# Hybrid transformer step: FFN, differential attention beside gated convolution, FFN

A Trainium2 kernel in Tile, and a series of changes to it. Each change is traced through the code, then its result is given.

The kernel keeps 1104 tokens in three column groups and runs one feed-forward block, a mixer and a second feed-forward block; each fp32 weight is split into a high and a low float32r tile, so a product takes three matmuls. The mixer first projects queries, keys and values and spills them. It then runs a convolution phase: `conv_chunk` is a generator that yields nine times per chunk, and between yields the loop issues deferred DMAs from `due` and at most one stage of the paged sample attention. Prompt attention and the output projection follow in pools of their own. Tile derives the semaphores from accesses and slots; `in_turn` orders matmuls behind earlier PE work, and during the convolution phase every `dma` on the sync queue is kept in program order.

## The inputs

The reference program's inputs, by name, type and shape:

~~~text
x_prompt: float32 [1, 1024, 1024]
x_sample: float32 [8, 8, 1024]
cache_k: float32 [1, 80, 128, 4, 2, 64]
cache_v: float32 [1, 80, 128, 4, 128]
state_conv: float32 [1, 8, 2, 512]
page_table: int32 [8, 8]
meta_tokens: float32 [16, 1024]
ffn1_pre_g: float32 [1, 1024]
ffn1_w_gate: float32 [1, 1024, 2816]
ffn1_w_up: float32 [1, 1024, 2816]
ffn1_w_down: float32 [1, 2816, 1024]
ffn1_post_g: float32 [1, 1024]
mix_pre_g: float32 [1, 1024]
w_in: float32 [1, 1024, 3072]
lambda_q1: float32 [1, 64]
lambda_k1: float32 [1, 64]
lambda_q2: float32 [1, 64]
lambda_k2: float32 [1, 64]
subln_g: float32 [1, 128]
conv_w: float32 [1, 3, 512]
w_out: float32 [1, 1024, 1024]
mix_post_g: float32 [1, 1024]
ffn2_pre_g: float32 [1, 1024]
ffn2_w_gate: float32 [1, 1024, 2816]
ffn2_w_up: float32 [1, 1024, 2816]
ffn2_w_down: float32 [1, 2816, 1024]
ffn2_post_g: float32 [1, 1024]
~~~

## The kernel

This version passes the check below.

~~~python
import math
from contextlib import ExitStack
import concourse.bass as bass
import concourse.tile as tile
from concourse import mybir
from concourse._compat import with_exitstack
F32 = mybir.dt.float32
F32R = mybir.dt.float32r
I32 = mybir.dt.int32
AF = mybir.ActivationFunctionType
ALU = mybir.AluOpType
AX = mybir.AxisListType
P = 128
D = 1024
C = D // P
N_META, SEQ = 16, 1024
TP = N_META + SEQ
DB, DT = 8, 8
TS = DB * DT
T = TP + TS
TG = [(0, 384), (384, 768), (768, 1104)]
H, DH, DV = 4, 64, 128
FF = 2816
NF = FF // P
BLOCKS = [2] * 11
PAGE, NPG = 128, 8
LAMBDA_INIT = 0.8 - 0.6 * math.exp(-0.0)
RMS_EPS, SUBLN_EPS = 1e-6, 1e-5
BW = 1104
K_ID, K_OND, K_ONV, K_MASK, K_MNEW, K_E, K_SEL, K_SGN = 0, 128, 256, 384, 896, 1536, 1568, 1600
K_W = 1602
@with_exitstack
def hybrid_step(ctx: ExitStack, tc: tile.TileContext, ins, outs, n_pool):
    nc = tc.nc
    pool = lambda name, bufs, space=None: ctx.enter_context(
        tc.tile_pool(name=name, bufs=bufs, **({"space": space} if space else {})))
    const = pool("const", 1)
    tmp = pool("tmp", 3)
    small = pool("small", 3)
    yp = pool("yp", 1)
    hs = pool("hs", 5)
    rawp = pool("raw", 2)
    dram = pool("dram", 1, bass.MemoryType.DRAM)
    def enter_pool(name, space=bass.MemoryType.SB):
        guard = tc.tile_pool(name=name, bufs=1, space=space, reuse_waits="tile")
        return guard, guard.__enter__()
    def enter_psum(name, **banks):
        guard, p = enter_pool(name, bass.MemoryType.PSUM)
        return guard, (p, banks)
    def leave(*guards):
        for g in guards:
            g.__exit__(None, None, None)
    MIX_BANKS = {"qk": 3, "fl": 2, "po": 2, "op": 1}
    MIX = {"qk": 9, "p": 6, "at": 5, "w": 4}
    FFN_BANKS = {"mm": 4, "dn": 3, "st": 1}
    ps_guard, psum = enter_psum("ps_in", **FFN_BANKS)
    act_guard, act = enter_pool("act_in")
    w_guard, wp = enter_pool("w_in")
    sync = nc.sync
    in_order, last_dma = [False], [None]
    def dma(dst, src):
        got = sync.dma_start(dst, src)
        last_dma[0] = got.ins
        return tc.keep_in_program_order(got) if in_order[0] else got
    uid = [0]
    def nm(s):
        uid[0] += 1
        return f"{s}_{uid[0]}"
    def work(dt=F32):
        return hs.tile([P, BW], dt, tag="hs", name=nm("w"))
    def raw_tile(n=1024):
        return rawp.tile([P, BW], F32, tag="raw", name=nm("raw"))[:, :n]
    W_BUFS = [10]
    def w_tile():
        return wp.tile([P, 1024], F32R, tag="w", name=nm("w"), bufs=W_BUFS[0])
    def bank(tag):
        p, banks = psum
        return p.tile([P, 512], F32, tag=tag, name=nm(tag), bufs=banks[tag])
    cst = const.tile([P, K_W], F32, name="cst")
    sync.dma_start(cst, ins["consts"])
    ident = cst[:, K_ID:K_ID + P]
    onesD = cst[:, K_OND:K_OND + P]
    onesV = cst[:, K_ONV:K_ONV + P]
    gains = const.tile([P, 6, C], F32, name="gains")
    sync.dma_start(gains, ins["gains"])
    misc = const.tile([P, 13], F32, name="misc")
    sync.dma_start(misc, ins["misc"])
    lamv = tmp.tile([P, 4, DH], F32, tag="q", name="lamv", bufs=1)
    sync.dma_start(lamv, ins["lams"].to_broadcast([P, 4, DH]))
    pt = const.tile([1, DB * NPG], I32, name="pt")
    sync.dma_start(pt, ins["page_table"])
    G_F1PRE, G_F1POST, G_MPRE, G_MPOST, G_F2PRE, G_F2POST = range(6)
    for g in (G_F1POST, G_F2POST):
        nc.vector.tensor_scalar(gains[:, g, :], gains[:, g, :], 0.5, None, op0=ALU.mult)
    one = const.tile([1, 1], F32, name="one")
    nc.vector.memset(one, 1.0)
    sub_g = const.tile([P, 1], F32, name="sub_g")
    nc.vector.tensor_scalar(sub_g, misc[:, 12:13], 1.0 - LAMBDA_INIT, None, op0=ALU.mult)
    eps_r = const.tile([P, 1], F32, name="eps_r")
    nc.vector.memset(eps_r, RMS_EPS)
    eps_s = const.tile([P, 1], F32, name="eps_s")
    nc.vector.memset(eps_s, SUBLN_EPS)
    lt = tmp.tile([P, 2, DH], F32, tag="r", name="lt", bufs=2)
    nc.vector.tensor_tensor(lt, lamv[:, 0::2, :], lamv[:, 1::2, :], op=ALU.mult)
    ls = const.tile([P, 2], F32, name="ls")
    nc.vector.tensor_reduce(ls, lt, op=ALU.add, axis=AX.X)
    nc.scalar.activation(ls, ls, AF.Exp)
    lr = const.tile([P, 2], F32, name="lr")
    nc.vector.memset(lr[:, 0:1], 1.0)
    nc.vector.scalar_tensor_tensor(lr[:, 1:2], ls[:, 1:2], -LAMBDA_INIT, ls[:, 0:1],
                                   op0=ALU.add, op1=ALU.subtract)
    sgn = const.tile([P, 1], F32, name="sgn")
    nc.vector.scalar_tensor_tensor(sgn, cst[:, K_SGN + 1:K_SGN + 2], lr[:, 1:2],
                                   cst[:, K_SGN:K_SGN + 1], op0=ALU.mult, op1=ALU.add)
    x_spill = [dram.tile([P, C, b - a], F32, name=f"x_spill{i}") for i, (a, b) in enumerate(TG)]
    x_mid = [dram.tile([P, C, b - a], F32, name=f"x_mid{i}") for i, (a, b) in enumerate(TG)]
    qk_spill = dram.tile([8, P, 2, TP], F32, name="qk_spill")
    v_spill = dram.tile([H, P, 2, 9, DV], F32, name="v_spill")
    part_spill = [dram.tile([P, C, b - a], F32, name=f"part_spill{i}") for i, (a, b) in enumerate(TG)]
    oc_spill = dram.tile([8, P, T], F32, name="oc_spill")
    def split_unit(src, low_on):
        hi, lo = w_tile(), w_tile()
        raw = raw_tile()
        dma(raw, src)
        nc.scalar.activation(hi, raw, AF.Copy)
        low_on.tensor_tensor(lo, raw, hi.bitcast(F32), op=ALU.subtract)
        return hi, lo
    last_pe = [None]
    def three(ps, lh, ll, rh, rl, first, last):
        nc.tensor.matmul(ps, lh, rh, start=first, stop=False)
        nc.tensor.matmul(ps, lh, rl, start=False, stop=False)
        last_pe[0] = nc.tensor.matmul(ps, ll, rh, start=False, stop=last).ins
    def in_turn(f, *args):
        with tc.issue_after(last_pe[0]):
            return f(*args)
    TMP = {"q": 1, "r": 2, "sq": 2, "ss": 3, "xr": 4}
    def temp(tag, n):
        return tmp.tile([P, 384], F32, tag=tag, name=nm(tag), bufs=TMP[tag])[:, :n]
    def rsqrt(r, ss_ps, n, eps_t, eps, load=True, on=nc.vector):
        q = temp("q", n)
        if load:
            tc.keep_in_program_order(nc.scalar.preload_act_table_set("natural_log_exp_and_others"))
        nc.scalar.activation(q, ss_ps, AF.Ln, bias=eps_t)
        nc.scalar.activation(r, q, AF.Exp, scale=-0.5)
        nc.scalar.activation(q, r, AF.Square)
        nc.vector.scalar_tensor_tensor(q, ss_ps, eps, q, op0=ALU.add, op1=ALU.mult)
        on.tensor_scalar(q, q, -0.5, 1.5, op0=ALU.mult, op1=ALU.add)
        on.tensor_tensor(r, r, q, op=ALU.mult)
        return r
    def sq_add(ss, src, first, n, on):
        if first:
            nc.scalar.activation(ss, src, AF.Square)
        else:
            s = temp("sq", n)
            nc.scalar.activation(s, src, AF.Square)
            on.tensor_tensor(ss, ss, s, op=ALU.add)
    def mean_r(r, ss, n):
        ps = bank("st")[:, :n]
        nc.tensor.matmul(ps, onesD, ss, start=True, stop=True)
        return rsqrt(r, ps, n, eps_r, RMS_EPS)
    def norm_r(i, ss):
        n = TG[i][1] - TG[i][0]
        return mean_r(const.tile([P, n], F32, tag=f"R{i}", name=nm("R"), bufs=1), ss, n)
    def act_tiles(i):
        n = TG[i][1] - TG[i][0]
        return (act.tile([P, C, n], F32R, tag=f"ah{i}", name=nm("ah")),
                act.tile([P, C, n], F32R, tag=f"al{i}", name=nm("al")))
    def y_tile(i):
        return yp.tile([P, C, TG[i][1] - TG[i][0]], F32, tag=f"y{i}", name=nm("y"))
    def split_gain(ah, al, x, c, g):
        gc = gains[:, g, c:c + 1]
        nc.scalar.activation(ah[:, c, :], x, AF.Copy, scale=gc)
        nc.vector.scalar_tensor_tensor(al[:, c, :], x, gc, ah[:, c, :].bitcast(F32), op0=ALU.mult, op1=ALU.subtract)
    AD = [1, 1, 0, 1, 1, 0, 1, 0]
    SQ = [1, 1, 0, 0, 0, 0, 0, 0]
    def junction(i, y, ss, res, g_post, g_pre, dst):
        n = TG[i][1] - TG[i][0]
        if g_pre is None:
            xr = act.tile([P, C, n], F32, tag=f"ah{i}", name=nm("xr"), bufs=1)
            sync.dma_start(xr, res)
            xs = [xr[:, c, :] for c in range(C)]
        else:
            xs = [temp("xr", n) for _ in range(C)]
            for c in range(C):
                sync.dma_start(xs[c], res[:, c, :])
        r = mean_r(temp("r", n), ss, n)
        if g_pre is not None:
            ss2 = temp("ss", n)
            ah, al = act_tiles(i)
        for c in range(C):
            x = y[:, c, :]
            nc.vector.scalar_tensor_tensor(x, x, gains[:, g_post, c:c + 1], r, op0=ALU.mult, op1=ALU.mult)
            (nc.gpsimd if g_pre is not None or AD[c] else nc.vector).tensor_tensor(x, x, xs[c], op=ALU.add)
            if g_pre is not None:
                split_gain(ah, al, x, c, g_pre)
                sq_add(ss2, x, c == 0, n, nc.gpsimd if SQ[c] else nc.vector)
            elif c % 2:
                sync.dma_start(dst[:, c - 1:c + 1, :], y[:, c - 1:c + 1, :])
        if g_pre is None:
            yield None
        else:
            sync.dma_start(dst, y)
            yield ah, al
            yield norm_r(i, ss2)
    class Inputs:
        def __init__(self):
            self.of = [None] * 3
        def __getitem__(self, i):
            return self.of[i]
        def halves(self, i, gen):
            self.of[i] = next(gen)
        def rms(self, i, gen):
            self.of[i] += (next(gen),)
    def products(i, ws):
        ps = [bank("mm")[:, :TG[i][1] - TG[i][0]] for _ in ws]
        for c in range(C):
            s = slice(c * P, (c + 1) * P)
            for p_, w in zip(ps, ws):
                three(p_, w[0][:, s], w[1][:, s], a[i][0][:, c, :], a[i][1][:, c, :], c == 0, c == C - 1)
        return ps
    def meet(gens, run, n, tail):
        if tail:
            in_turn(run, 0, [0])
            in_turn(tail)
            a.rms(1, gens[1])
            a.halves(2, gens[2])
        else:
            run(0, [0])
            a.halves(2, gens[2])
            a.rms(1, gens[1])
        for u in range(1, n):
            in_turn(run, 0, [u])
        for u in range(n):
            in_turn(run, 1, [u])
        a.rms(2, gens[2])
        for u in range(n):
            in_turn(run, 2, [u])
    def ffn(gens, pre, tail, w_gu, w_dn, g_post, g_pre, res, dst, fetch):
        ys = [y_tile(i) for i in range(3)]
        f0 = 0
        for b, nb in enumerate(BLOCKS):
            last = b == len(BLOCKS) - 1
            fs = range(f0, f0 + nb)
            f0 += nb
            gu, sg, wd = {}, {}, {}
            hid = {}
            def gate(i, f, pg):
                t0, t1 = TG[i]
                g = sg[f][:, t0:t1]
                nc.vector.tensor_tensor(g, pg, a[i][2], op=ALU.mult)
                nc.scalar.activation(g, g, AF.Silu)
                nc.gpsimd.tensor_tensor(g, g, a[i][2], op=ALU.mult)
            def half(i, f, x):
                if (f, i) in hid:
                    n = TG[i][1] - TG[i][0]
                    return hid[f, i][:, x * n:(x + 1) * n]
                return hid[f][x][:, TG[i][0]:TG[i][1]]
            def up(i, f, pu):
                v = sg[f][:, TG[i][0]:TG[i][1]]
                hh, hl = half(i, f, 0), half(i, f, 1)
                nc.vector.tensor_tensor(v, v, pu, op=ALU.mult)
                nc.scalar.activation(hh, v, AF.Copy)
                nc.vector.tensor_tensor(hl, v, hh.bitcast(F32), op=ALU.subtract)
            def down(i, d):
                t0, t1 = TG[i]
                ps = bank("dn")[:, :t1 - t0]
                s = slice(d * P, (d + 1) * P)
                for f in fs:
                    three(ps, wd[f][0][:, s], wd[f][1][:, s], half(i, f, 0), half(i, f, 1), f == fs[0], f == fs[-1])
                if b == 0:
                    nc.scalar.activation(ys[i][:, d, :], ps, AF.Copy)
                else:
                    nc.vector.tensor_tensor(ys[i][:, d, :], ys[i][:, d, :], ps, op=ALU.add)
            def w_down(f):
                wd[f] = split_unit(w_dn[f * P:(f + 1) * P, :], nc.vector)
            if not last:
                todo = [(f, x) for f in fs for x in range(2)]
                if b == 0:
                    head, todo = todo[:3], todo[3:]
                    hid[0] = work(F32R), work(F32R)
                    sg[0], sg[1] = work(), work()
                    pre.append(split_unit(w_gu[1, 0], nc.gpsimd))
                    def run(i, us):
                        for u, ps in zip(us, products(i, [pre[u] for u in us])):
                            f, x = head[u]
                            (gate, up)[x](i, f, ps)
                    meet(gens, run, 3, tail)
                for f, x in todo:
                    w = split_unit(w_gu[f, x], nc.gpsimd)
                    if f not in sg:
                        sg[f] = work()
                    if x and f not in hid:
                        hid[f] = work(F32R), work(F32R)
                    for i in range(3):
                        (gate, up)[x](i, f, products(i, [w])[0])
                for f in fs:
                    w_down(f)
                for d in range(0, C, 2):
                    for i in range(3):
                        down(i, d)
                        down(i, d + 1)
                continue
            for f in fs:
                sg[f] = work()
                w = split_unit(w_gu[f, 0], nc.gpsimd)
                for i in range(3):
                    gate(i, f, products(i, [w])[0])
            for f in fs:
                gu[f] = split_unit(w_gu[f, 1], nc.gpsimd)
            for f in fs:
                w_down(f)
            pre = [fetch(0)] if fetch else None
            nxt, gens = Inputs(), []
            def ups(i, f):
                hid[f, i] = work(F32R)
                up(i, f, products(i, [gu[f]])[0])
            def downs(i):
                n = TG[i][1] - TG[i][0]
                ss = temp("ss", n)
                for d in range(C):
                    down(i, d)
                    sq_add(ss, ys[i][:, d, :], d == 0, n, (nc.vector, nc.gpsimd)[d % 2])
                gens.append(junction(i, ys[i], ss, res[i], g_post, g_pre, dst[i]))
            def ended(i):
                if fetch:
                    nxt.halves(i, gens[i])
                else:
                    next(gens[i])
            f, g = fs
            ups(0, f)
            in_turn(ups, 0, g)
            in_turn(ups, 1, f)
            in_turn(downs, 0)
            in_turn(ups, 1, g)
            in_turn(ups, 2, f)
            ended(0)
            in_turn(downs, 1)
            if fetch:
                nxt.rms(0, gens[0])
            in_turn(ups, 2, g)
            ended(1)
            if not fetch:
                in_turn(downs, 2)
                ended(2)
        return (nxt, gens, pre + [fetch(1)], lambda: downs(2)) if fetch else None
    pre = [split_unit(ins["w1_gu"][0, x], nc.gpsimd) for x in range(2)]
    def enter(i):
        n = TG[i][1] - TG[i][0]
        x = y_tile(i)
        ah, al = act_tiles(i)
        ss = temp("ss", n)
        for c in range(C):
            sync.dma_start(x[:, c, :], ins[f"x{i}"][:, c, :])
            split_gain(ah, al, x[:, c, :], c, G_F1PRE)
            sq_add(ss, x[:, c, :], c == 0, n, nc.gpsimd)
        yield ah, al
        yield norm_r(i, ss)
    a, gens = Inputs(), [enter(i) for i in range(3)]
    a.halves(0, gens[0])
    a.halves(1, gens[1])
    a.rms(0, gens[0])
    a, gens, pre, tail = ffn(gens, pre, None, ins["w1_gu"], ins["w1_dn"], G_F1POST, G_MPRE,
                       [ins[f"x{i}"] for i in range(3)], x_spill,
                       lambda u: split_unit(ins["w_in"][u], nc.gpsimd))
    w_in = ins["w_in"]
    extra = yp.tile([P, 2112], F32, tag="y2", name="extra")
    qs = extra[:, 0:1024].rearrange("p (h b q) -> p h b q", h=H, b=DB)
    ks = extra[:, 1024:1344].rearrange("p (h k) -> p h k", h=H)
    o_s = extra[:, 1344:1600].rearrange("p (h b q) -> p h b q", h=H, b=DB)
    v_new = extra[:80, 1600:2112]
    nc.gpsimd.memset(extra[:, 0:1024], 0.0)
    def proj(u):
        w = split_unit(w_in[u], nc.gpsimd)
        return lambda i: products(i, [w])[0]
    def prompt_part(i):
        return TG[i][0], min(TG[i][1], TP)
    def qk_part(i, x, ps):
        nc.vector.tensor_tensor(x[:, TG[i][0]:TG[i][1]], ps, a[i][2], op=ALU.mult)
    def store(u, x):
        h = u % 4
        if u < 8:
            hl = yp.tile([P, 2, TP], F32R, tag=f"y{u % 2}", name=nm("hl"))
            nc.scalar.activation(hl[:, 0, :], x[:, :TP], AF.Copy)
            nc.gpsimd.tensor_tensor(hl[:, 1, :], x[:, :TP], hl[:, 0, :].bitcast(F32), op=ALU.subtract)
            sync.dma_start(qk_spill[u], hl.bitcast(F32))
        if u < 4:
            for m in range(2):
                r = slice(m * DH, (m + 1) * DH)
                nc.vector.tensor_copy(qs[r, h, :, m * 8:m * 8 + 8], x[r, TP:T].rearrange("p (b q) -> p b q", b=DB))
        elif u < 8:
            nc.vector.tensor_copy(ks[:, h, :], x[:, T - 80:T])
            sync.dma_start(outs["k_t"][h], x[:, :T])
        else:
            sync.dma_start(outs["v_t"][h], x[:, :T])
            hl = yp.tile([P, 2, 9, DV], F32R, tag=f"y{u % 2}", name=nm("hl"))
            for j0, j1, n, rows in ((0, 4, P, P), (4, 8, P, P), (8, 9, 80, N_META)):
                ps = bank("dn")
                for j in range(j0, j1):
                    nc.tensor.transpose(ps[:n, (j - j0) * P:(j - j0 + 1) * P], x[:, j * P:j * P + n], ident)
                hi, lo = hl[:rows, 0, j0:j1, :], hl[:rows, 1, j0:j1, :]
                src = ps[:rows, :(j1 - j0) * P].rearrange("p (j e) -> p j e", j=j1 - j0)
                nc.scalar.activation(hi, src, AF.Copy)
                nc.vector.tensor_tensor(lo, src, hi.bitcast(F32), op=ALU.subtract)
            nc.scalar.activation(v_new[:, h * DV:(h + 1) * DV], ps[:80, :P], AF.Copy)
            sync.dma_start(v_spill[h, :, :, 0:8, :], hl[:, :, 0:8, :].bitcast(F32))
            sync.dma_start(v_spill[h, :N_META, :, 8, :], hl[:N_META, :, 8, :].bitcast(F32))
    def load_qk(h, new, got=(), n=6):
        got = list(got)
        for x in range(len(got), n):
            u, parts = ((h, (0, 1)), (4 + h, (0, 0)), (4 + h, (1, 1)))[x % 3]
            r = slice(x // 3 * DH, (x // 3 + 1) * DH)
            t = new()
            for half, part_ in enumerate(parts):
                dma(t[half * DH:(half + 1) * DH, :].bitcast(F32), qk_spill[u, r, part_, :])
            got.append(t)
        return got
    def load_v(h):
        t = act.tile([P, 2, 9, DV], F32R, tag="vs", name=nm("vs"), bufs=2)
        sync.dma_start(t[:, :, 0:8, :].bitcast(F32), v_spill[h, :, :, 0:8, :])
        sync.dma_start(t[:N_META, :, 8, :].bitcast(F32), v_spill[h, :N_META, :, 8, :])
        return t[:, 0], t[:, 1]
    later, ahead = [], []
    conv_units = [x + j for j in range(4) for x in (16, 20, 12)]
    def conv_unit():
        if conv_units and len(ahead) < 2:
            ahead.append(split_unit(w_in[conv_units.pop(0)], nc.gpsimd))
        w = ahead.pop(0)
        return lambda i: in_turn(products, i, [w])[0]
    def conv_chunk(j):
        taps = [misc[:, j * 3 + t:j * 3 + t + 1] for t in range(3)]
        width = lambda i: TG[i][1] - TG[i][0]
        gate = [temp("xr", width(i)) for i in range(3)]
        for x in range(2):
            get = conv_unit()
            for i in range(3):
                ps, g = get(i), gate[i]
                if x == 0:
                    nc.scalar.activation(g, ps, AF.Copy)
                    nc.gpsimd.tensor_tensor(g, g, a[i][2], op=ALU.mult)
                else:
                    nc.vector.tensor_tensor(g, g, ps, op=ALU.mult)
                yield
        u = wp.tile([P, TP + 2], F32, tag="u", name=nm("u"), bufs=1)
        us = tmp.tile([P, DB, 10], F32, tag="us", name=nm("us"), bufs=1)
        nc.gpsimd.memset(u[:, 0:2], 0.0)
        dma(us[:, :, 0:2], ins["state"][j])
        get = conv_unit()
        for i in range(3):
            T0, T1 = TG[i]
            t0, t1 = prompt_part(i)
            n = t1 - t0
            R, g = a[i][2], gate[i]
            nc.gpsimd.tensor_tensor(u[:, 2 + t0:2 + t1], g[:, :n], R[:, :n], op=ALU.mult)
            y = temp("ss", T1 - T0)
            nc.vector.tensor_scalar(y[:, :n], u[:, t0:t1], taps[0], None, op0=ALU.mult)
            for t in (1, 2):
                nc.vector.scalar_tensor_tensor(y[:, :n], u[:, t0 + t:t1 + t], taps[t], y[:, :n], op0=ALU.mult, op1=ALU.add)
            if i == 2:
                v3 = lambda ap: ap.rearrange("p (b q) -> p b q", b=DB)
                nc.vector.tensor_tensor(us[:, :, 2:10], v3(g[:, n:n + TS]), v3(R[:, n:n + TS]), op=ALU.mult)
                yy = v3(y[:, n:n + TS])
                nc.vector.tensor_scalar(yy, us[:, :, 0:8], taps[0], None, op0=ALU.mult)
                for t in (1, 2):
                    nc.vector.scalar_tensor_tensor(yy, us[:, :, t:t + 8], taps[t], yy, op0=ALU.mult, op1=ALU.add)
            nc.gpsimd.tensor_tensor(y, y, R, op=ALU.mult)
            co = temp("xr", T1 - T0)
            nc.vector.tensor_tensor(co, y, get(i), op=ALU.mult)
            later.append(lambda co=co, T0=T0, T1=T1: dma(oc_spill[4 + j][:, T0:T1], co))
            if i < 2:
                yield
        later.append(lambda: (dma(outs["conv_p"][j], u[:, TP:TP + 2]), dma(outs["conv_s"][j], us[:, :, 8:10])))
        yield
    def sub_norm(po, n, dst):
        sq = temp("sq", n)
        nc.scalar.activation(sq, po, AF.Square)
        ps = bank("po")[:, :n]
        nc.tensor.matmul(ps, onesV, sq, start=True, stop=True)
        r = rsqrt(temp("r", n), ps, n, eps_s, SUBLN_EPS, load=False, on=nc.gpsimd)
        o = temp("xr", n)
        nc.vector.scalar_tensor_tensor(o, po, sub_g, r, op0=ALU.mult, op1=ALU.mult)
        sync.dma_start(dst, o)
    def prompt_jobs(h, qk):
        pairs = {}
        def scores(qi):
            (q1, kh, kl), _ = [qk[h][0][x::3] for x in range(3)], None
            rows = N_META if qi == 0 else P
            q0 = 0 if qi == 0 else N_META + (qi - 1) * P
            nk = N_META + qi * P
            npc = -(-nk // 512)
            cuts = [(nk * x // npc) // 16 * 16 for x in range(npc)] + [nk]
            p = [act.tile([P, TP], F32, tag="p", name=nm("p"), bufs=MIX["p"]) for _ in range(2)]
            mx = small.tile([P, 2, 4], F32, tag="mx", name=nm("mx"), bufs=4)
            for m in range(2):
                for x in range(npc):
                    k0, k1 = cuts[x], cuts[x + 1]
                    ps = bank("qk")[:rows, :k1 - k0]
                    lt = q1[m][:, q0:q0 + rows]
                    nc.tensor.matmul(ps, lt, kh[m][:, k0:k1], start=True, stop=False)
                    last_pe[0] = nc.tensor.matmul(ps, lt, kl[m][:, k0:k1], start=False, stop=True).ins
                    if x == npc - 1:
                        if qi == 0:
                            mk = cst[:rows, K_MASK + 384:K_MASK + 384 + rows]
                        else:
                            mk = cst[:rows, K_MASK + 512 - (k1 - k0):K_MASK + 512]
                    else:
                        mk = cst[:rows, K_MASK:K_MASK + 1].to_broadcast([rows, k1 - k0])
                    nc.vector.tensor_tensor_reduce(p[m][:rows, k0:k1], ps, mk, scale=DH ** -0.5, scalar=-3e38,
                                                   op0=ALU.add, op1=ALU.max, accum_out=mx[:rows, m, x:x + 1])
            return rows, nk, npc, p, mx
        def weights(got):
            rows, nk, npc, p, mx = got
            nm_ = small.tile([P, 2], F32, tag="nm", name=nm("nm"))
            nc.vector.tensor_reduce(nm_[:rows], mx[:rows, :, :npc], op=ALU.max, axis=AX.X, negate=True)
            sm = small.tile([P, 2], F32, tag="sm", name=nm("sm"))
            for m in (1, 0):
                nc.scalar.activation(p[m][:rows, :nk], p[m][:rows, :nk], AF.Exp, bias=nm_[:rows, m:m + 1],
                                     accum_out=sm[:rows, m:m + 1])
            nc.vector.reciprocal(sm[:rows], sm[:rows])
            nc.vector.tensor_tensor(sm[:rows], sm[:rows], lr[:rows], op=ALU.mult)
            nc.gpsimd.tensor_scalar(p[1][:rows, :nk], p[1][:rows, :nk], sm[:rows, 1:2], 1.0, op0=ALU.mult, op1=ALU.mult)
            nc.vector.scalar_tensor_tensor(p[0][:rows, :nk], p[0][:rows, :nk], sm[:rows, 0:1], p[1][:rows, :nk],
                                           op0=ALU.mult, op1=ALU.add)
            return p[0]
        def halves(pr):
            qa, qb = 2 * pr + 1, 2 * pr + 2
            lead = N_META if pr == 0 else 0
            new = lambda: act.tile([P, 1088], F32R, tag="at", name=nm("at"), bufs=MIX["at"])
            if h and pr % 2:
                new = lambda: work(F32R)[:, :1088]
            tiles = [new().rearrange("p (j q) -> p j q", j=4) for _ in range(-(-(qb + 1) // 2))]
            pairs[pr] = tiles
            zero = lambda ap: nc.gpsimd.memset(ap.bitcast(F32), 0.0)
            for x in (0, 2):
                zero(tiles[qa // 2][:, x + qa % 2, lead:lead + P])
                zero(tiles[qb // 2][:N_META, x + qb % 2, lead:lead + P])
                if pr == 0:
                    zero(tiles[0][:, x:x + 2, 0:lead])
                    zero(tiles[1][:N_META, x, 0:lead])
            return tiles
        def flip(aw, qi):
            pr = max(qi - 1, 0) // 2
            rows = N_META if qi == 0 else P
            if qi == 0 or (qi % 2 and pr):
                halves(pr)
            tiles = pairs[pr]
            off = 0 if qi == 0 else (N_META if pr == 0 else 0) + (qi - 1) % 2 * P
            def out(ps, j0, n, kr):
                for j in range(j0, j0 + n, 2):
                    m = min(2, j0 + n - j)
                    src = ps[:kr, (j - j0) * P:(j - j0 + m) * P].rearrange("p (j q) -> p j q", q=P)[:, :, :rows]
                    t = tiles[j // 2]
                    dh, dl = t[:kr, 0:m, off:off + rows], t[:kr, 2:2 + m, off:off + rows]
                    nc.scalar.activation(dh, src, AF.Copy)
                    nc.vector.tensor_tensor(dl, src, dh.bitcast(F32), op=ALU.subtract)
            for j0 in range(0, qi, 4):
                js = range(j0, min(j0 + 4, qi))
                ps = bank("fl")
                for j in js:
                    nc.tensor.transpose(ps[:, (j - j0) * P:(j - j0) * P + rows], aw[:rows, j * P:(j + 1) * P],
                                        ident[:rows, :rows])
                out(ps, j0, len(js), P)
            ps = bank("fl")
            nc.tensor.transpose(ps[:N_META, :rows], aw[:rows, qi * P:qi * P + N_META], ident[:rows, :rows])
            t = tiles[qi // 2]
            dh, dl = t[:N_META, qi % 2, off:off + rows], t[:N_META, 2 + qi % 2, off:off + rows]
            nc.scalar.activation(dh, ps[:N_META, :rows], AF.Copy)
            nc.vector.tensor_tensor(dl, ps[:N_META, :rows], dh.bitcast(F32), op=ALU.subtract)
            if qi and qi % 2 == 0:
                w = 272 if pr == 0 else 256
                po = bank("po")[:, :w]
                for j in range(qi + 1):
                    t, jj = tiles[j // 2], j % 2
                    kr = N_META if j == qi else P
                    vh, vl = qk[h][1]
                    three(po, vh[:kr, j, :], vl[:kr, j, :], t[:kr, jj, :w], t[:kr, 2 + jj, :w],
                          j == 0, j == qi)
                c0 = 0 if pr == 0 else N_META + pr * 256
                sub_norm(po, w, oc_spill[h][:, c0:c0 + w])
        return [(lambda _, qi=qi: scores(qi), weights, lambda aw, qi=qi: flip(aw, qi)) for qi in range(9)]
    places = {}
    def page(pg, cache, tag):
        if tag not in places:
            t = yp.tile([P, 6, 512], F32, tag={"kp": "y0", "vp": "y1"}[tag], name=nm(tag))
            places[tag] = [t[:, n, :] for n in range(6)] + [None] * 3
        t = places[tag].pop(0)
        places[tag].append(t)
        if t is None:
            t = wp.tile([P, 512], F32, tag=tag, name=nm(tag), bufs=3)
        dma(t, cache[bass.ds(pg, 1)].rearrange("o p f -> (o p) f"))
        return t
    def sample_jobs(b):
        def load_k(after):
            with tc.issue_after(after):
                pages[b] = [sync.value_load(pt[0:1, b * NPG + g:b * NPG + g + 1], min_val=0, max_val=n_pool - 1)
                            for g in range(NPG)]
            kt.extend(page(pg, ins["cache_k"], "kp") for pg in pages[b])
        def load_v(_):
            vt.extend(page(pg, ins["cache_v"], "vp") for pg in pages[b])
        kt, vt, pages = [], [], {}
        def scores(_):
            p = wp.tile([P, BW], F32, tag="p", name=nm("p"), bufs=2)
            mx = small.tile([P, 2, 4], F32, tag="mx", name=nm("mx"), bufs=4)
            for x in range(3):
                ps = bank("sa")
                n = 512 if x < 2 else 80
                if x < 2:
                    for g in range(4):
                        for h in range(H):
                            nc.tensor.matmul(ps[32 * h:32 * h + 32, g * P:(g + 1) * P], qs[:, h, b, :],
                                             kt[4 * x + g][:, h * P:(h + 1) * P],
                                             start=True, stop=True, tile_position=(0, 32 * h))
                    mk = cst[:, K_MASK:K_MASK + 1].to_broadcast([P, n])
                else:
                    for h in range(H):
                        last_pe[0] = nc.tensor.matmul(ps[32 * h:32 * h + 32, :80], qs[:, h, b, :], ks[:, h, :],
                                                      start=True, stop=True, tile_position=(0, 32 * h)).ins
                    mk = cst[:, K_MNEW + b * 80:K_MNEW + b * 80 + 80]
                nc.vector.tensor_tensor_reduce(p[:, 512 * x:512 * x + n], ps[:, :n], mk, scale=DH ** -0.5, scalar=-3e38,
                                               op0=ALU.add, op1=ALU.max, accum_out=mx[:, 0, x:x + 1])
            return p, mx
        def weights(got):
            p, mx = got
            nm_ = small.tile([P, 2], F32, tag="nm", name=nm("nm"))
            nc.vector.tensor_reduce(nm_[:, 0:1], mx[:, 0, :3], op=ALU.max, axis=AX.X, negate=True)
            sm = small.tile([P, 2], F32, tag="sm", name=nm("sm"))
            nc.scalar.activation(p[:, :1104], p[:, :1104], AF.Exp, bias=nm_[:, 0:1], accum_out=sm[:, 0:1])
            nc.vector.reciprocal(sm[:, 0:1], sm[:, 0:1])
            nc.vector.tensor_tensor(sm[:, 0:1], sm[:, 0:1], sgn, op=ALU.mult)
            comb = small.tile([P, 32], F32, tag="comb", name=nm("comb"), bufs=2)
            nc.vector.tensor_scalar(comb, cst[:, K_E:K_E + 32], sm[:, 0:1], None, op0=ALU.mult)
            ps = bank("sa")
            for j in range(9):
                kr = P if j < 8 else 80
                last_pe[0] = nc.tensor.matmul(ps[:kr, 32 * j:32 * j + 32], p[:, P * j:P * j + kr], comb,
                                              start=True, stop=True).ins
            at = wp.tile([P, 9, 32], F32, tag="sat", name=nm("sat"), bufs=1)
            nc.vector.tensor_copy(at[:, 0:8, :], ps[:, 0:256].rearrange("p (j q) -> p j q", q=32))
            nc.vector.tensor_copy(at[:80, 8, :], ps[:80, 256:288])
            return at
        def values(at):
            pv = bank("sa")
            for r in range(2):
                for g in range(4):
                    j = 4 * r + g
                    nc.tensor.matmul(pv[32 * g:32 * g + 32, :], at[:, j, :], vt[j],
                                     start=(r == 0), stop=(r == 1 and g > 0), tile_position=(0, 32 * g))
            last_pe[0] = nc.tensor.matmul(pv[0:32, :], at[:80, 8, :], v_new, start=False, stop=True,
                                          tile_position=(0, 0)).ins
            ob = wp.tile([P, 512], F32, tag="ob", name=nm("ob"), bufs=1)
            nc.scalar.activation(ob, pv, AF.Copy)
            return ob
        def gather(ob):
            ps = bank("sa")
            for h in range(H):
                last_pe[0] = nc.tensor.matmul(ps[:, h * 8:h * 8 + 8], ob[:, h * DV:(h + 1) * DV],
                                              cst[:, K_SEL + 8 * h:K_SEL + 8 * h + 8], start=True, stop=True).ins
            nc.vector.tensor_copy(o_s[:, :, b, :], ps[:, :32].rearrange("p (h q) -> p h q", h=H))
            if b == DB - 1:
                sub_norm(o_s.rearrange("p h b q -> p (h b q)"), 256,
                         oc_spill[0:4, :, TP:T].rearrange("h p t -> p h t"))
        return [scores, weights, values, gather], load_k, load_v
    xq = [work() for _ in range(4)]
    pre += [split_unit(w_in[u], nc.gpsimd) for u in (2, 3)]
    def run(i, us):
        for u, ps in zip(us, products(i, [pre[u] for u in us])):
            qk_part(i, xq[u], ps)
    meet(gens, run, 4, tail)
    for u in range(12):
        if u >= 4:
            xq.append(work())
            get = proj(u)
            for i in range(3):
                qk_part(i, xq[u], get(i))
        store(u, xq[u])
    leave(w_guard, ps_guard)
    ps_guard, psum = enter_psum("ps_conv", mm=4, sa=2, po=2)
    w_guard, wp = enter_pool("w_conv")
    W_BUFS[0] = 4
    tc.keep_in_program_order(nc.scalar.preload_act_table_set("natural_log_exp_and_others"))
    def advance(running, new):
        nxt = []
        for job, got in running + [(j, None) for j in new]:
            got = job[0](got)
            if job[1:]:
                nxt.append((job[1:], got))
        return nxt
    in_order[0] = True
    ahead += [split_unit(w_in[conv_units.pop(0)], nc.gpsimd) for _ in range(2)]
    samples = [sample_jobs(b) for b in range(DB)]
    samples[0][1](last_dma[0])
    samples[0][2](None)
    state, qk0, due = {}, [], []
    def stage(b, x):
        state[b] = in_turn(samples[b][0][x], state.get(b))
        if x in (0, 2) and b + 1 < DB:
            later.append(lambda: samples[b + 1][1 + x // 2](last_dma[0]))
    turns = [(0, 0), None]
    for b in range(DB):
        turns += [(b + 1, 0)] * (b < DB - 1) + [(b, x) for x in (1, 2, 3)]
    for n, _ in enumerate(g for j in range(4) for g in conv_chunk(j)):
        for f in due:
            f()
        due, later[:] = later[:], []
        if n and turns:
            turn = turns.pop(0)
            if turn:
                stage(*turn)
        if 24 <= n < 29:
            qk0 = load_qk(0, lambda: work(F32R)[:, :TP], qk0, n - 23)
    for f in due + later:
        f()
    in_order[0] = False
    leave(w_guard, act_guard, ps_guard)
    ps_guard, psum = enter_psum("ps_mix", **MIX_BANKS)
    act_guard, act = enter_pool("mix")
    w_guard, wp = enter_pool("w_mix")
    new_qk = lambda: act.tile([P, TP], F32R, tag="qk", name=nm("qk"), bufs=MIX["qk"])
    w_out = ins["w_out"]
    mc = [yp.tile([P, C, b - a_], F32R, tag=f"y{i}", name=nm("mc")) for i, (a_, b) in enumerate(TG)]
    wc, loaded = {}, [None]
    def split_mix(m, raw, chunk, lo_on):
        for i, (t0, t1) in enumerate(TG):
            hi, lo = m[i][:, chunk, :], m[i][:, 4 + chunk, :]
            nc.scalar.activation(hi, raw[:, t0:t1], AF.Copy)
            lo_on.tensor_tensor(lo, raw[:, t0:t1], hi.bitcast(F32), op=ALU.subtract)
    def half_products(ps, w, m):
        for k in range(4):
            s = slice(k * P, (k + 1) * P)
            three(ps, w[0][:, s], w[1][:, s], m[:, k, :], m[:, 4 + k, :], k == 0, k == 3)
    def conv_part(d, i):
        if not wc:
            for k in range(4):
                raw = raw_tile(T)
                sync.dma_start(raw, oc_spill[4 + k])
                split_mix(mc, raw, k, (nc.gpsimd, nc.vector)[k % 2])
        if d not in wc:
            hi, lo = [wp.tile([P, 512], F32R, tag="w", name=nm("w"), bufs=MIX["w"]) for _ in range(2)]
            raw = raw_tile(512)
            loaded[0] = sync.dma_start(raw, w_out[1, d // 2, :, d % 2 * 512:d % 2 * 512 + 512]).ins
            nc.scalar.activation(hi, raw, AF.Copy)
            nc.gpsimd.tensor_tensor(lo, raw, hi.bitcast(F32), op=ALU.subtract)
            wc[d] = hi, lo
        n = TG[i][1] - TG[i][0]
        ps = bank("op")[:, :n]
        half_products(ps, wc[d], mc[i])
        t = temp("ss", n)
        nc.scalar.activation(t, ps, AF.Copy)
        sync.dma_start(part_spill[i][:, d, :], t)
    todo = [(d, i) for d in range(C) for i in range(3)]
    qk = {0: (load_qk(0, new_qk, qk0), load_v(0))}
    running = []
    jobs = [job for h in range(H) for job in prompt_jobs(h, qk)]
    for step, job in enumerate(jobs):
        if step % 9 == 4 and step // 9 + 1 < H:
            with tc.issue_after(loaded[0]):
                qk[step // 9 + 1] = load_qk(step // 9 + 1, new_qk), load_v(step // 9 + 1)
        running = advance(running, [job])
        while len(todo) * len(jobs) > 24 * (len(jobs) - step - 1):
            in_turn(conv_part, *todo.pop(0))
    while running:
        running = advance(running, [])
    leave(w_guard, act_guard, ps_guard)
    ps_guard, psum = enter_psum("ps_out", **FFN_BANKS)
    w_guard, wp = enter_pool("w_out")
    act_guard, act = enter_pool("act_out")
    W_BUFS[0] = 10
    wo = [split_unit(w_out[0, x], nc.gpsimd) for x in range(4)]
    ma = [act.tile([P, C, b - a_], F32R, tag=f"al{i}", name=nm("ma"), bufs=1) for i, (a_, b) in enumerate(TG)]
    ys = [y_tile(i) for i in range(3)]
    for y, part_ in zip(ys, part_spill):
        sync.dma_start(y, part_)
    for i, (t0, t1) in enumerate(TG):
        raw = act.tile([P, C, t1 - t0], F32, tag=f"ah{i}", name=nm("raw"), bufs=1)
        for k0, k1 in ((0, 3), (3, 4)):
            sync.dma_start(raw[:, k0:k1, :], oc_spill[k0:k1, :, t0:t1].rearrange("h p t -> p h t"))
            hi, lo = ma[i][:, k0:k1, :], ma[i][:, 4 + k0:4 + k1, :]
            nc.scalar.activation(hi, raw[:, k0:k1, :], AF.Copy)
            nc.vector.tensor_tensor(lo, raw[:, k0:k1, :], hi.bitcast(F32), op=ALU.subtract)
    pre = [split_unit(ins["w2_gu"][0, 0], nc.gpsimd)]
    ss = [temp("ss", b - a_) for a_, b in TG]
    a, gens = Inputs(), []
    def out_proj(i):
        n = TG[i][1] - TG[i][0]
        for ds in (range(0, 4), range(4, 8)):
            ps = [bank("mm")[:, :n] for _ in ds]
            for k in range(4):
                for d, p_ in zip(ds, ps):
                    w, s = wo[d // 2], slice(d % 2 * 512 + k * P, d % 2 * 512 + (k + 1) * P)
                    three(p_, w[0][:, s], w[1][:, s], ma[i][:, k, :], ma[i][:, 4 + k, :], k == 0, k == 3)
            for d, p_ in zip(ds, ps):
                y = ys[i][:, d, :]
                nc.vector.tensor_tensor(y, y, p_, op=ALU.add)
                sq_add(ss[i], y, d == 0, n, (nc.vector, nc.gpsimd)[d % 2])
        gens.append(junction(i, ys[i], ss[i], x_spill[i], G_MPOST, G_F2PRE, x_mid[i]))
    out_proj(0)
    in_turn(out_proj, 1)
    a.halves(0, gens[0])
    a.rms(0, gens[0])
    a.halves(1, gens[1])
    pre.append(split_unit(ins["w2_gu"][0, 1], nc.gpsimd))
    ffn(gens, pre, lambda: out_proj(2), ins["w2_gu"], ins["w2_dn"], G_F2POST, None, x_mid, [outs[f"y{i}"] for i in range(3)], None)
    leave(act_guard, w_guard, ps_guard)
def _launch(arrays, n_pool):
    import concourse.bacc as bacc
    nc = bacc.Bacc("TRN2", target_bir_lowering=False, num_devices=1)
    ins = {k: nc.dram_tensor(f"in_{k}", v.shape, mybir.dt.from_np(v.dtype), kind="ExternalInput").ap()
           for k, v in arrays.items()}
    shapes = {"k_t": (H, P, T), "v_t": (H, P, T), "conv_p": (4, P, 2), "conv_s": (4, P, DB, 2)}
    shapes |= {f"y{i}": (P, C, b - a) for i, (a, b) in enumerate(TG)}
    outs = {k: nc.dram_tensor(f"out_{k}", s, F32, kind="ExternalOutput").ap() for k, s in shapes.items()}
    with tile.TileContext(nc, schedule_with_timeline_sim=True) as tc:
        hybrid_step(tc, ins, outs, n_pool)
    return nc
def _lay_out(np, i):
    f = np.float32
    g = lambda a: np.ascontiguousarray(a)
    x = np.concatenate([i["meta_tokens"], i["x_prompt"][0], i["x_sample"].reshape(TS, D)], 0)
    xt = x.T.reshape(C, P, T).transpose(1, 0, 2)
    a = {f"x{n}": g(xt[:, :, t0:t1]) for n, (t0, t1) in enumerate(TG)}
    cols = lambda w: w.reshape(C, P, -1, P).transpose(2, 1, 0, 3).reshape(-1, P, 1024)
    for n, s in (("w1", "ffn1"), ("w2", "ffn2")):
        a[f"{n}_gu"] = g(np.stack([cols(i[f"{s}_w_gate"][0]), cols(i[f"{s}_w_up"][0])], 1))
        a[f"{n}_dn"] = g(i[f"{s}_w_down"][0])
    w = i["w_in"][0]
    a["w_in"] = g(cols(w))
    a["w_out"] = g(cols(i["w_out"][0]).reshape(4, 2, P, 2, 512).transpose(3, 0, 2, 1, 4).reshape(2, 4, P, 1024))
    a["gains"] = g(np.stack([i[k][0].reshape(C, P).T for k in
                             ("ffn1_pre_g", "ffn1_post_g", "mix_pre_g", "mix_post_g", "ffn2_pre_g", "ffn2_post_g")], 1))
    a["misc"] = g(np.concatenate([i["conv_w"][0].reshape(3, 4, P).transpose(2, 1, 0).reshape(P, 12),
                                  i["subln_g"][0].reshape(P, 1)], 1))
    a["lams"] = g(np.stack([i[f"lambda_{k}"][0] for k in ("q1", "k1", "q2", "k2")])[None])
    a["page_table"] = g(i["page_table"].reshape(1, DB * NPG))
    n_pool = i["cache_k"].shape[1]
    a["cache_k"] = g(i["cache_k"][0].reshape(n_pool, PAGE, H, P).transpose(0, 3, 2, 1).reshape(n_pool, P, 512))
    a["cache_v"] = g(i["cache_v"][0].reshape(n_pool, PAGE, 512))
    a["state"] = g(i["state_conv"][0].reshape(DB, 2, 4, P).transpose(2, 3, 0, 1))
    c = np.zeros((P, K_W), f)
    r = np.arange(P)
    c[:, K_ID:K_ID + P] = np.eye(P)
    c[:, K_OND:K_OND + P] = 1.0 / D
    c[:, K_ONV:K_ONV + P] = 1.0 / DV
    neg = f(-8e30)
    c[:, K_MASK + 384:K_MASK + 512] = np.where(r[None, :] <= r[:, None], 0, neg)
    q = r % 8
    for b in range(DB):
        t = np.arange(80) - 16
        ok = (t[None, :] // 8 == b) & (t[None, :] >= 0) & (t[None, :] % 8 <= q[:, None])
        c[:, K_MNEW + b * 80:K_MNEW + b * 80 + 80] = np.where(ok, 0, neg)
    used = r % 32 < 16
    hq = (r // 32) * 8 + q
    c[:, K_E:K_E + 32] = (hq[:, None] == np.arange(32)[None, :]) & used[:, None]
    for h in range(H):
        c[:, K_SEL + 8 * h:K_SEL + 8 * h + 8] = (r[:, None] % 32 == 8 * h + np.arange(8)[None, :])
    c[:, K_SGN] = r % 32 < 8
    c[:, K_SGN + 1] = (r % 32 >= 8) & used
    a["consts"] = c
    return a, n_pool
def kernel(**inputs):
    import numpy as np
    from concourse.bass_utils import run_bass_kernel_spmd
    arrays, n_pool = _lay_out(np, {k: np.asarray(v) for k, v in inputs.items()})
    nc = _launch(arrays, n_pool)
    r = run_bass_kernel_spmd(nc, [{f"in_{k}": v for k, v in arrays.items()}], core_ids=[0]).results[0]
    g = lambda k: r[f"out_{k}"]
    y = np.concatenate([g(f"y{n}") for n in range(3)], 2).transpose(2, 1, 0).reshape(T, D)
    kt = g("k_t").transpose(2, 0, 1).reshape(T, H, 2, DH)
    v = g("v_t").transpose(2, 0, 1)
    cp = g("conv_p").transpose(2, 0, 1).reshape(2, 512)
    cs = g("conv_s").transpose(2, 3, 0, 1).reshape(DB, 2, 512)
    c = np.ascontiguousarray
    return (c(y[N_META:TP][None]), c(y[TP:].reshape(DB, DT, D)),
            c(kt[:TP][None, None]), c(v[:TP][None, None]), c(cp[None, None]),
            c(kt[TP:].reshape(1, DB, DT, H, 2, DH)), c(v[TP:].reshape(1, DB, DT, H, DV)), c(cs[None]))
~~~

## The check

Each version is built for the chip and then run in the instruction-level simulator with its race detector on. The run must end, and the outputs must be finite and agree with the reference within bounds. A version can fail by a data race (a PSUM bank conflict among them), a semaphore race, a deadlock, NaN or inf, wrong values, a read of memory that it has not written, or a refusal by the build. The simulator fills memory that was never written with NaN and refuses most reads of bytes that still belong to an earlier tile. Tile gives a tile its slot at its first write; tiles of one tag take their slots in the order in which the code first writes them, while other ready work may be reordered; a deadlock over slots is found when the kernel is built.

## Change 1, to the kernel above

~~~diff
--- before.py
+++ after.py
@@ -422,7 +422,7 @@
     later, ahead = [], []
     conv_units = [x + j for j in range(4) for x in (16, 20, 12)]
     def conv_unit():
-        if conv_units and len(ahead) < 2:
+        if conv_units:
             ahead.append(split_unit(w_in[conv_units.pop(0)], nc.gpsimd))
         w = ahead.pop(0)
         return lambda i: in_turn(products, i, [w])[0]
~~~

`conv_unit` now splits the next entry of `conv_units` on every call while any remain, instead of only when `ahead` holds fewer than two units. Two things are to be checked: whether each new unit's `"w"` tiles can obtain slots among the four while earlier units await their products, and whether the program-ordered `dma` into its `raw_tile` never precedes work that it must wait for.

`W_BUFS[0] = 4` gives tag `"w"` four slots, two units of `hi` and `lo`, and the two units split before the loop fill them. Ten of the twelve entries remain, so call k, counted from 0, appends unit k+2 while k is at most 9 and pops unit k; `ahead` is never empty at a pop. Unit k+2 takes the slots of unit k, which come free after the 72 matmuls of its three `products` calls. Those are written after the split, yet they need only unit k's tiles, `a[i]`, `"mm"` banks and earlier PE work. The waiting `hi` write lets other ready scalar work pass, so the slots are freed.

Tag `raw` has two slots, so the `dma` for unit k+2 waits until `hi` and `lo` of unit k have read their `raw`. These need the slots of unit k-2, whose products were written at call k-2. The `oc_spill` stores that free `"xr"` tiles for their results are written earlier too. Everything this `dma` waits for stands before it in the program, and the DMAs behind it move on.

Verdict: it passes the check.

Result: the version passed the check.

## Change 2, on top of change 1

~~~diff
--- before.py
+++ after.py
@@ -1,5 +1,5 @@
 import math
-from contextlib import ExitStack
+from contextlib import ExitStack, contextmanager, nullcontext
 import concourse.bass as bass
 import concourse.tile as tile
 from concourse import mybir
@@ -57,11 +57,10 @@
     act_guard, act = enter_pool("act_in")
     w_guard, wp = enter_pool("w_in")
     sync = nc.sync
-    in_order, last_dma = [False], [None]
+    in_order = [False]
     def dma(dst, src):
-        got = sync.dma_start(dst, src)
-        last_dma[0] = got.ins
-        return tc.keep_in_program_order(got) if in_order[0] else got
+        ins_ = sync.dma_start(dst, src)
+        return tc.keep_in_program_order(ins_) if in_order[0] else ins_
     uid = [0]
     def nm(s):
         uid[0] += 1
@@ -427,6 +426,10 @@
         w = ahead.pop(0)
         return lambda i: in_turn(products, i, [w])[0]
     def conv_chunk(j):
+        u = wp.tile([P, TP + 2], F32, tag="u", name=nm("u"), bufs=1)
+        us = tmp.tile([P, DB, 10], F32, tag="us", name=nm("us"), bufs=1)
+        nc.gpsimd.memset(u[:, 0:2], 0.0)
+        dma(us[:, :, 0:2], ins["state"][j])
         taps = [misc[:, j * 3 + t:j * 3 + t + 1] for t in range(3)]
         width = lambda i: TG[i][1] - TG[i][0]
         gate = [temp("xr", width(i)) for i in range(3)]
@@ -440,10 +443,6 @@
                 else:
                     nc.vector.tensor_tensor(g, g, ps, op=ALU.mult)
                 yield
-        u = wp.tile([P, TP + 2], F32, tag="u", name=nm("u"), bufs=1)
-        us = tmp.tile([P, DB, 10], F32, tag="us", name=nm("us"), bufs=1)
-        nc.gpsimd.memset(u[:, 0:2], 0.0)
-        dma(us[:, :, 0:2], ins["state"][j])
         get = conv_unit()
         for i in range(3):
             T0, T1 = TG[i]
@@ -577,7 +576,7 @@
                 c0 = 0 if pr == 0 else N_META + pr * 256
                 sub_norm(po, w, oc_spill[h][:, c0:c0 + w])
         return [(lambda _, qi=qi: scores(qi), weights, lambda aw, qi=qi: flip(aw, qi)) for qi in range(9)]
-    places = {}
+    places, paged = {}, []
     def page(pg, cache, tag):
         if tag not in places:
             t = yp.tile([P, 6, 512], F32, tag={"kp": "y0", "vp": "y1"}[tag], name=nm(tag))
@@ -586,15 +585,15 @@
         places[tag].append(t)
         if t is None:
             t = wp.tile([P, 512], F32, tag=tag, name=nm(tag), bufs=3)
-        dma(t, cache[bass.ds(pg, 1)].rearrange("o p f -> (o p) f"))
+        paged.append(dma(t, cache[bass.ds(pg, 1)].rearrange("o p f -> (o p) f")).ins)
         return t
     def sample_jobs(b):
-        def load_k(after):
-            with tc.issue_after(after):
+        def load_k():
+            with tc.issue_after(paged[-2 * NPG - 1]) if b > 1 else nullcontext():
                 pages[b] = [sync.value_load(pt[0:1, b * NPG + g:b * NPG + g + 1], min_val=0, max_val=n_pool - 1)
                             for g in range(NPG)]
             kt.extend(page(pg, ins["cache_k"], "kp") for pg in pages[b])
-        def load_v(_):
+        def load_v():
             vt.extend(page(pg, ins["cache_v"], "vp") for pg in pages[b])
         kt, vt, pages = [], [], {}
         def scores(_):
@@ -685,15 +684,15 @@
                 nxt.append((job[1:], got))
         return nxt
     in_order[0] = True
-    ahead += [split_unit(w_in[conv_units.pop(0)], nc.gpsimd) for _ in range(2)]
+    ahead.append(split_unit(w_in[conv_units.pop(0)], nc.gpsimd))
     samples = [sample_jobs(b) for b in range(DB)]
-    samples[0][1](last_dma[0])
-    samples[0][2](None)
+    samples[0][1]()
+    samples[0][2]()
     state, qk0, due = {}, [], []
     def stage(b, x):
         state[b] = in_turn(samples[b][0][x], state.get(b))
         if x in (0, 2) and b + 1 < DB:
-            later.append(lambda: samples[b + 1][1 + x // 2](last_dma[0]))
+            later.append(samples[b + 1][1 + x // 2])
     turns = [(0, 0), None]
     for b in range(DB):
         turns += [(b + 1, 0)] * (b < DB - 1) + [(b, x) for x in (1, 2, 3)]
@@ -808,7 +807,7 @@
     shapes = {"k_t": (H, P, T), "v_t": (H, P, T), "conv_p": (4, P, 2), "conv_s": (4, P, DB, 2)}
     shapes |= {f"y{i}": (P, C, b - a) for i, (a, b) in enumerate(TG)}
     outs = {k: nc.dram_tensor(f"out_{k}", s, F32, kind="ExternalOutput").ap() for k, s in shapes.items()}
-    with tile.TileContext(nc, schedule_with_timeline_sim=True) as tc:
+    with tile.TileContext(nc) as tc:
         hybrid_step(tc, ins, outs, n_pool)
     return nc
 def _lay_out(np, i):
~~~

`conv_chunk` allocates and first writes `u` and `us` at its start, `ahead` begins with one unit, page loads are ordered through `paged`, and timeline-simulated scheduling is dropped. Two things are to be checked: whether the program-ordered `dma` into a new `us` can follow every read of the previous `us`, and whether `paged[-2 * NPG - 1]` names an already issued load of an earlier sample.

Tags `u` and `us` have one slot each, and a chunk yields nine times, so chunk 1 covers n = 9 to 17. Its last segment puts the `conv_p` and `conv_s` stores into `later`; at n = 17 `due` takes them, and they are written after yield 18. Resuming for n = 18 starts `conv_chunk(2)`, whose first lines now write `u` and `us`. The stage at n = 16, weights of sample 3, defers nothing, and what the stage at n = 17 defers is written after yield 19, so no page load falls between.

The sync order is therefore: state load into the new `us`, `raw` load of the split, `oc_spill` store, `conv_p` store, `conv_s` store. The state load needs the single `us` slot, which chunk 1's tile holds until its `conv_s` store. That store is a program-ordered `dma` behind the state load. The new `u` is caught too: its memset needs the slot that the `conv_p` store frees.

`paged` holds 24 entries at `load_k` of sample 2 and 40 at sample 3, so index -17 names entries 7 and 23, both already written. That place holds; the circle over `us` stops the build.

Verdict: it deadlocks.

Result: the version deadlocked.

~~~text
DeadlockException: Deadlock detected!
Tile u_1055_9607 (needed by I-9609, InstMemset from kernel.py::431) is waiting for a slot of tag 'u' of pool 'w_conv' (bufs=1); all of that tag's slots are held by u_984_8867.
Tile us_1056_9608 (needed by I-9610, InstDMACopy from kernel.py::62) is waiting for a slot of tag 'us' of pool 'tmp' (bufs=1); all of that tag's slots are held by us_985_8868.
If the tiles on a line above must be live at the same time, raise bufs= for their tag or give some of them another tag.
  line 861, in kernel: nc = _launch(arrays, n_pool)
  line 810, in _launch: with tile.TileContext(nc) as tc:
~~~

## Change 3, on top of change 1

~~~diff
--- before.py
+++ after.py
@@ -1,5 +1,5 @@
 import math
-from contextlib import ExitStack
+from contextlib import ExitStack, contextmanager, nullcontext
 import concourse.bass as bass
 import concourse.tile as tile
 from concourse import mybir
@@ -57,11 +57,10 @@
     act_guard, act = enter_pool("act_in")
     w_guard, wp = enter_pool("w_in")
     sync = nc.sync
-    in_order, last_dma = [False], [None]
+    in_order = [False]
     def dma(dst, src):
-        got = sync.dma_start(dst, src)
-        last_dma[0] = got.ins
-        return tc.keep_in_program_order(got) if in_order[0] else got
+        ins_ = sync.dma_start(dst, src)
+        return tc.keep_in_program_order(ins_) if in_order[0] else ins_
     uid = [0]
     def nm(s):
         uid[0] += 1
@@ -577,7 +576,7 @@
                 c0 = 0 if pr == 0 else N_META + pr * 256
                 sub_norm(po, w, oc_spill[h][:, c0:c0 + w])
         return [(lambda _, qi=qi: scores(qi), weights, lambda aw, qi=qi: flip(aw, qi)) for qi in range(9)]
-    places = {}
+    places, paged = {}, []
     def page(pg, cache, tag):
         if tag not in places:
             t = yp.tile([P, 6, 512], F32, tag={"kp": "y0", "vp": "y1"}[tag], name=nm(tag))
@@ -586,15 +585,15 @@
         places[tag].append(t)
         if t is None:
             t = wp.tile([P, 512], F32, tag=tag, name=nm(tag), bufs=3)
-        dma(t, cache[bass.ds(pg, 1)].rearrange("o p f -> (o p) f"))
+        paged.append(dma(t, cache[bass.ds(pg, 1)].rearrange("o p f -> (o p) f")).ins)
         return t
     def sample_jobs(b):
-        def load_k(after):
-            with tc.issue_after(after):
+        def load_k():
+            with tc.issue_after(paged[-2 * NPG - 1]) if b > 1 else nullcontext():
                 pages[b] = [sync.value_load(pt[0:1, b * NPG + g:b * NPG + g + 1], min_val=0, max_val=n_pool - 1)
                             for g in range(NPG)]
             kt.extend(page(pg, ins["cache_k"], "kp") for pg in pages[b])
-        def load_v(_):
+        def load_v():
             vt.extend(page(pg, ins["cache_v"], "vp") for pg in pages[b])
         kt, vt, pages = [], [], {}
         def scores(_):
@@ -685,15 +684,15 @@
                 nxt.append((job[1:], got))
         return nxt
     in_order[0] = True
-    ahead += [split_unit(w_in[conv_units.pop(0)], nc.gpsimd) for _ in range(2)]
+    ahead.append(split_unit(w_in[conv_units.pop(0)], nc.gpsimd))
     samples = [sample_jobs(b) for b in range(DB)]
-    samples[0][1](last_dma[0])
-    samples[0][2](None)
+    samples[0][1]()
+    samples[0][2]()
     state, qk0, due = {}, [], []
     def stage(b, x):
         state[b] = in_turn(samples[b][0][x], state.get(b))
         if x in (0, 2) and b + 1 < DB:
-            later.append(lambda: samples[b + 1][1 + x // 2](last_dma[0]))
+            later.append(samples[b + 1][1 + x // 2])
     turns = [(0, 0), None]
     for b in range(DB):
         turns += [(b + 1, 0)] * (b < DB - 1) + [(b, x) for x in (1, 2, 3)]
@@ -808,7 +807,7 @@
     shapes = {"k_t": (H, P, T), "v_t": (H, P, T), "conv_p": (4, P, 2), "conv_s": (4, P, DB, 2)}
     shapes |= {f"y{i}": (P, C, b - a) for i, (a, b) in enumerate(TG)}
     outs = {k: nc.dram_tensor(f"out_{k}", s, F32, kind="ExternalOutput").ap() for k, s in shapes.items()}
-    with tile.TileContext(nc, schedule_with_timeline_sim=True) as tc:
+    with tile.TileContext(nc) as tc:
         hybrid_step(tc, ins, outs, n_pool)
     return nc
 def _lay_out(np, i):
~~~

`ahead` starts with one unit instead of two, `last_dma` gives way to a list `paged` that orders the page-index loads, and `TileContext` loses its timeline-simulation argument. Two things are to be checked: whether `paged[-2 * NPG - 1]` names an already issued page load at each `load_k` with `b > 1`, and whether `conv_unit` keeps live units within the four `"w"` slots.

Each `page` call appends one instruction to `paged`, eight per load. For b of 0 and 1 `nullcontext()` stands in. `load_k` of sample 2 follows two key loads and one value load, 24 entries, so `paged[-2 * NPG - 1]` is entry 7, the last key page of sample 0. Sample 3 finds 40 entries and takes entry 23; sample 4 finds 56 and takes entry 39, and 16 more stand there each time. The named load is always written earlier, so the edge from the index loads points backward, and each page `dma` follows its own index by data.

With one unit in `ahead`, eleven entries remain. Call k, from 0, appends unit k+1 while k is at most 10 and pops unit k, so units k and k+1 are live: four tiles on four `"w"` slots. Unit k+1 reuses unit k-1, whose products were all written before call k; its `raw` reuses that of unit k-1, already split. The state load of `us` still stands five yields after the previous chunk's stores. Each of these orders comes from an access, a slot, an `issue_after` edge or a kept `dma`, none from the timeline argument.

Verdict: it passes the check.

Result: the version passed the check.
